# A change to a kernel

A Trainium2 kernel in raw Bass. Each change is traced through the code before it is run; then its result is given, and at the end why.

## The inputs

From the reference program:

~~~python
D_MODEL = 1024
BATCH = 1
SEQ = 1024
DEPTH = 1
HEAD_DIM = D_MODEL // 16
ATTN_HEADS = 8
ATTN_KV_HEADS = 2
ATTN_GROUP = ATTN_HEADS // ATTN_KV_HEADS
ATTN_WIDTH = ATTN_HEADS * HEAD_DIM
KV_WIDTH = ATTN_KV_HEADS * HEAD_DIM
WINDOW = 128
BLOCK = 128
ROPE_THETA = 10000.0
POOL_WINDOWS = (2, 4, 8, 16)
POOL_GROUPS = 4
POOL_WIDTH = D_MODEL - ATTN_WIDTH
POOL_CH = POOL_WIDTH // POOL_GROUPS
MIX_WIDTH = ATTN_WIDTH + POOL_WIDTH
IN_WIDTH = ATTN_WIDTH + 2 * KV_WIDTH + POOL_WIDTH
PEER_HEADS = 8
PEER_N_KEYS = 128
PEER_N_EXPERTS = PEER_N_KEYS * PEER_N_KEYS
PEER_TOPK = 16
PEER_QDIM = 256
PEER_HALF = PEER_QDIM // 2
PEER_CHUNK = 128
DEEPNORM_ALPHA = (2.0 * DEPTH) ** 0.25
DEEPNORM_BETA = (8.0 * DEPTH) ** -0.25
LN_EPS = 1e-5
kernel_name = "hybrid_swa_sink_pool_peer_deepnorm_adaln"
_drawn_inputs = setup_inputs
def setup_inputs(seed: int = 0) -> dict:
    key = jax.random.key(seed)
    ks = jax.random.split(key, 20)
    def nrm(k, shape, s):
        return jax.random.normal(k, shape, jnp.float32) * s
    col_scale = jnp.concatenate([
        jnp.ones((ATTN_WIDTH + KV_WIDTH,), jnp.float32),
        jnp.full((KV_WIDTH + POOL_WIDTH,), DEEPNORM_BETA, jnp.float32)])
    return {
        "x": nrm(ks[0], (BATCH, SEQ, D_MODEL), 1.0),
        "c": nrm(ks[1], (BATCH, D_MODEL), 1.0),
        "w_ada": nrm(ks[2], (DEPTH, D_MODEL, 6 * D_MODEL), 0.1 * D_MODEL ** -0.5),
        "b_ada": nrm(ks[3], (DEPTH, 6 * D_MODEL), 0.02),
        "w_in": nrm(ks[4], (DEPTH, D_MODEL, IN_WIDTH), D_MODEL ** -0.5) * col_scale,
        "attn_sinks": nrm(ks[5], (DEPTH, ATTN_HEADS), 1.0),
        "w_pool": nrm(ks[6], (DEPTH, POOL_GROUPS, POOL_CH, POOL_CH), POOL_CH ** -0.5),
        "pool_scale": 1.0 + nrm(ks[7], (DEPTH, POOL_WIDTH), 0.02),
        "w_out": nrm(ks[8], (DEPTH, MIX_WIDTH, D_MODEL), DEEPNORM_BETA * MIX_WIDTH ** -0.5),
        "ln1_g": 1.0 + nrm(ks[9], (DEPTH, D_MODEL), 0.02),
        "ln1_b": nrm(ks[10], (DEPTH, D_MODEL), 0.02),
        "w_pq": nrm(ks[11], (DEPTH, D_MODEL, PEER_HEADS * PEER_QDIM), D_MODEL ** -0.5),
        "peer_k1": nrm(ks[12], (DEPTH, PEER_N_KEYS, PEER_HALF), PEER_HALF ** -0.5),
        "peer_k2": nrm(ks[13], (DEPTH, PEER_N_KEYS, PEER_HALF), PEER_HALF ** -0.5),
        "peer_u": nrm(ks[14], (DEPTH, PEER_N_EXPERTS, D_MODEL), D_MODEL ** -0.5),
        "peer_v": nrm(ks[15], (DEPTH, PEER_N_EXPERTS, D_MODEL), DEEPNORM_BETA),
        "ln2_g": 1.0 + nrm(ks[16], (DEPTH, D_MODEL), 0.02),
        "ln2_b": nrm(ks[17], (DEPTH, D_MODEL), 0.02),
    }
def setup_inputs(seed=0):
    import zlib
    import numpy as np
    out = dict(_drawn_inputs(seed))
    spreads = {}
    factors = {'attn_sinks': 8.0, 'pool_scale': 3.447, 'ln2_g': 2.86, 'ln2_b': 2.874}
    for name, (base, spread) in spreads.items():
        noise = np.random.default_rng([zlib.crc32(name.encode()), seed]).standard_normal(out[name].shape)
        drawn = base * np.exp(spread * noise) if base else spread * noise
        out[name] = __import__('jax').numpy.asarray(drawn.astype(out[name].dtype))
    for name, factor in factors.items():
        out[name] = (out[name] * factor).astype(out[name].dtype)
    return out
~~~

## The kernel

This version passes the check below. Parts that the changes do not touch are left out, as marked.

~~~python
from contextlib import ExitStack
import concourse.bass as bass
from concourse import mybir
ALU = mybir.AluOpType
ACT = mybir.ActivationFunctionType
AX = mybir.AxisListType
F32 = mybir.dt.float32
F32R = mybir.dt.float32r
BF16 = mybir.dt.bfloat16
U32 = mybir.dt.uint32
P = 128
D = 1024
DC = D // P
SEQ = 1024
TILES = SEQ // P
HD = 64
HALF = HD // 2
HEADS, KV_HEADS = 8, 2
QW, KVW = HEADS * HD, KV_HEADS * HD
POOLS = (2, 4, 8, 16)
PG = len(POOLS)
PW = D - QW
PEER_HEADS, KEYS, TOPK = 8, 128, 16
NQ = 2 * PEER_HEADS
EXPERTS = KEYS * KEYS
ALPHA = 2.0 ** 0.25
EPS = 1e-5
NEG = -1e30
LOWEST = -3.0e38
NB = 512
RECTS = ((0, 2, 16), (2, 8, 5), (8, 16, 1))
CAND = sum((a1 - a0) * w for a0, a1, w in RECTS)
ROW_START = [sum((min(a, a1) - a0) * w for a0, a1, w in RECTS if a > a0) for a in range(TOPK)]
NTH = TOPK - 1
HALF_T = 64
PIECES = SEQ // HALF_T
C_IDENT = 0
C_IOTA = C_IDENT + P
C_START = C_IOTA + P
C_DSTART = C_START + NTH
C_WIDTH = C_DSTART + NTH
M_MASK = 0
M_BAND = M_MASK + 4 * P
M_COS = M_BAND + PG * 3 * P
M_SIN = M_COS + TILES * HALF
M_WIDTH = M_SIN + TILES * HALF
class Chain:
    def __init__(self, eng, sem):
        self.eng, self.sem, self.n = eng, sem, 0
    def step(self, ins):
        ins.then_inc(self.sem, 1)
        self.n += 1
    def wait(self):
        self.eng.wait_ge(self.sem, self.n)
    def link(self, ins):
        self.step(ins)
        self.wait()
    def clear(self):
        self.wait()
        self.eng.sem_clear(self.sem)
        self.n = 0
def modulation(nc, d, keep):
    CH = 6 * D // NB
    RING = 3
    with ExitStack() as ctx:
        sb = lambda n, s, t=F32: ctx.enter_context(nc.sbuf_tensor(n, s, t))
        sem = lambda n: ctx.enter_context(nc.semaphore(n))
        c_col = sb("c_col", [P, DC])
        c_act = sb("c_act", [P, DC])
        c_rep = sb("c_rep", [P, DC, P])
        ones = sb("ones", [1, P])
        bias = sb("bias", [1, RING, NB])
        wada = sb("wada", [P, RING, DC, NB])
        pool_row = sb("pool_row", [PG, P])
        ps = [ctx.enter_context(nc.psum_tensor(f"ps_mod{i}", [P, NB], F32)) for i in range(2)]
        ps_turn = ctx.enter_context(nc.psum_tensor("ps_turn", [P, PG], F32))
        c_in, const_in, silu_done = sem("c_in"), sem("const_in"), sem("silu_done")
        ones_set, rep_ready = sem("ones_set"), sem("rep_ready")
        w_in = [sem(f"wada_in{i}") for i in range(RING)]
        mod_sum, mod_out = sem("mod_sum"), sem("mod_out")
        gate2_out, turned = sem("gate2_out"), sem("pool_turned")
        pool_ready, rows_in = sem("pool_ready"), sem("ada_rows_in")
        block = ctx.enter_context(nc.Block())
        w_view = d["w_ada"].rearrange("a (p j) n -> (a p) j n", j=DC)
        @block.sync
        def _(sp):
            sp.dma_start(c_col[:, :], d["c"].rearrange("a (p j) -> (a p) j", j=DC)).then_inc(c_in, 16)
            for n in range(CH):
                if n >= RING:
                    sp.wait_ge(mod_sum, n - RING + 1)
# ... lines 91 to 97 stand in the diff
        @block.gpsimd
        def _(pool):
            nc.gpsimd.memset(ones[:, :], 1.0).then_inc(ones_set, 1)
        @block.scalar
        def _(act):
            act.dma_start(keep["const"][:, :], d["const"]).then_inc(const_in, 16)
            act.dma_start(keep["mix_const"][:, :], d["mix_const"]).then_inc(keep["mix_in"], 16)
            act.dma_start(pool_row[:, :], d["pool_scale"].rearrange("a (g p) -> (a g) p", p=P)).then_inc(rows_in, 16)
            act.wait_ge(c_in, 16)
            nc.scalar.activation(c_act[:, :], c_col[:, :], ACT.Silu).then_inc(silu_done, 1)
        @block.tensor
        def _(pe):
            pe.wait_ge(const_in, 16)
            pe.wait_ge(rows_in, 16)
            nc.tensor.transpose(ps_turn[:, 0:PG], pool_row[:, :], keep["const"][0:PG, 0:PG]).then_inc(turned, 1)
            pe.wait_ge(rep_ready, 1)
            pe.wait_ge(ones_set, 1)
            for n in range(CH):
                pe.wait_ge(w_in[n % RING], 32 * (n // RING + 1))
                if n >= 2:
                    pe.wait_ge(mod_out, n - 1)
                for j in range(DC):
                    nc.tensor.matmul(ps[n % 2][:, :], c_rep[:, j, :], wada[:, n % RING, j, :], start=(j == 0), stop=False)
                nc.tensor.matmul(ps[n % 2][:, :], ones[:, :], bias[:, n % RING, :],
                                 start=False, stop=True).then_inc(mod_sum, 1)
        @block.vector
        def _(dve):
            dve.wait_ge(silu_done, 1)
            for j in range(DC):
                last = nc.vector.tensor_copy(c_rep[:, j, :], c_act[:, j:j + 1].to_broadcast([P, P]))
            last.then_inc(rep_ready, 1)
            dve.wait_ge(turned, 1)
            nc.vector.tensor_copy(keep["pool_col"][:, :], ps_turn[:, :]).then_inc(pool_ready, 1)
            for n in range(CH):
                dve.wait_ge(mod_sum, n + 1)
                kind = n * NB // D
# ... lines 134 to 143 stand in the diff
        sem = lambda n: ctx.enter_context(nc.semaphore(n))
        ps = lambda n, w: ctx.enter_context(nc.psum_tensor(n, [P, w], F32))
        const, mix_const, mod, h2T = keep["const"], keep["mix_const"], keep["mod"], keep["h2T"]
        ident = const[:, C_IDENT:C_IDENT + P]
        w_in, w_out = keep["w_in"], keep["w_out"]
        w_pool = sb("w_pool", [P, PG, P])
        ln_g, ln_b = sb("ln1_gain", [P, D]), sb("ln1_bias", [P, D])
        sink = sb("sink", [P, HEADS])
        xt, xr = sb("x_tile", [P, D]), sb("x_residual", [P, D])
        h, hT = sb("h_tile", [P, D]), sb("hT", [P, DC, P])
        rot_a, rot_b = sb("rot_a", [P, 10 * HD]), sb("rot_b", [P, 10 * HD])
        qk = sb("qk", [P, 10 * HD])
        qT, kT = sb("qT", [P, 4, P]), sb("kT", [P, 2, P])
        v, pin = sb("v", [P, 2, KVW]), sb("pool_in", [P, 2, PW])
        s = sb("scores", [P, 2, 4, 2 * P])
        pT = sb("probsT", [P, 8, P])
        small = sb("small", [P, 5, HEADS])
        pooledT = rot_a[:, 0:PW]
        mixT = sb("mixT", [P, DC, P])
        y, h2 = sb("y", [P, D]), sb("h2", [P, D])
        stats, mv, rstd = sb("stats", [P, 2, 6]), sb("mean_var", [P, 2]), sb("rstd", [P, 2])
        power = sb("power", [P, 1])
        ps_t, ps_p, ps_s, ps_o = ps("ps_t", 2 * NB), ps("ps_p", 3 * NB), ps("ps_s", 2 * NB), ps("ps_o", NB)
        w_ready, x_in, xr_in, x1_out = sem("mix_rows_in"), sem("x_in"), sem("xr_in"), sem("x1_out")
        zeroed = sem("zeroed")
        h_ready, h_turned, hT_ready, proj_done = sem("h_ready"), sem("h_turned"), sem("hT_ready"), sem("proj_done")
        rope_done, qk_turned, qkT_ready, vp_ready = sem("rope_done"), sem("qk_turned"), sem("qkT_ready"), sem("vp_ready")
        scores_done, s_ready, negm_ready, exp_done = sem("scores_done"), sem("s_ready"), sem("negm_ready"), sem("exp_done")
        rden_ready, probs_ready, pT_done, pT_ready = sem("rden_ready"), sem("probs_ready"), sem("pT_done"), sem("pT_ready")
        pv_done, mixa_ready, pooled_done, pooledT_ready = sem("pv_done"), sem("mixa_ready"), sem("pooled_done"), sem("pooledT_ready")
        y_done, mixb_ready, out_done, out_taken, res_done = (
            sem("y_done"), sem("mixb_ready"), sem("out_done"), sem("out_taken"), sem("res_done"))
        var_ready, rstd_ready, x1_ready, h2_ready = sem("var_ready"), sem("rstd_ready"), sem("x1_ready"), sem("h2_ready")
        h2_turned, h2T_ready = sem("h2_turned"), sem("h2T_ready")
        dve_chain, pool_chain = sem("dve_chain1"), sem("pool_chain1")
        block = ctx.enter_context(nc.Block())
        x_view = d["x"].rearrange("a (t p) n -> (a t) p n", p=P)
        def over_tiles(eng, body):
            body(0)
            body(1)
            with eng.Fori(2, TILES - 1) as i:
                body(i)
            body(TILES - 1)
        first = lambda i: isinstance(i, int) and i == 0
        final_tile = lambda i: isinstance(i, int) and i == TILES - 1
        @block.sync
        def _(sp):
            sp.dma_start(xt[:, :], x_view[0]).then_inc(x_in, 16)
            def store_x1(i):
# ... lines 193 to 204 stand in the diff
            store_x1(TILES - 1)
            sp.wait_ge(x1_out, 16 * TILES)
        @block.gpsimd
        def _(pool):
            nc.gpsimd.memset(kT[:, 0, :], 0.0).then_inc(zeroed, 1)
            nc.gpsimd.memset(v[:, 0, :], 0.0).then_inc(zeroed, 1)
            nc.gpsimd.memset(pin[:, 0, :], 0.0).then_inc(zeroed, 1)
            nc.gpsimd.memset(power[:, :], -0.5).then_inc(zeroed, 1)
            chain = Chain(pool, pool_chain)
            def make_h(i):
                pool.wait_ge(x_in, 16 * i + 16)
                if at_least(i, 1):
                    pool.wait_ge(h_turned, i)
                chain.link(nc.gpsimd.tensor_tensor(h[:, :], xt[:, :], mod[:, 1, :], ALU.mult))
                nc.gpsimd.tensor_tensor(h[:, :], h[:, :], mod[:, 0, :], ALU.add).then_inc(h_ready, 1)
                chain.clear()
            def make_h2(i):
                pool.wait_ge(var_ready, i + 1)
                nc.gpsimd.tensor_tensor(rstd[:, 0:1], rstd[:, 1:2], power[:, :], ALU.pow).then_inc(rstd_ready, 1)
                if at_least(i, 1):
                    pool.wait_ge(h2_turned, i)
                pool.wait_ge(x1_ready, i + 1)
                chain.link(nc.gpsimd.tensor_tensor(h2[:, :], y[:, :], mod[:, 4, :], ALU.mult))
                nc.gpsimd.tensor_tensor(h2[:, :], h2[:, :], mod[:, 3, :], ALU.add).then_inc(h2_ready, 1)
                chain.clear()
            def body(i):
                if not final_tile(i):
                    make_h(i + 1)
                if not first(i):
                    make_h2(i - 1)
            make_h(0)
            over_tiles(pool, body)
            make_h2(TILES - 1)
        @block.scalar
        def _(act):
            for dst, name in ((ln_g, "ln1_g"), (ln_b, "ln1_b")):
                act.dma_start(dst[:, :], d[name].to_broadcast([P, D])).then_inc(w_ready, 16)
            act.dma_start(sink[:, :], d["attn_sinks"].to_broadcast([P, HEADS])).then_inc(w_ready, 16)
            act.dma_start(w_pool[:, :, :], d["w_pool"].rearrange("a g p n -> (a p) g n")).then_inc(w_ready, 16)
            def take_hT(i):
                act.wait_ge(h_turned, i + 1)
                nc.scalar.activation(hT[:, :, :], ps_t[:, :].rearrange("p (j t) -> p j t", t=P), ACT.Copy).then_inc(hT_ready, 1)
            def take_values(i):
                act.wait_ge(proj_done, i + 1)
                nc.scalar.activation(pin[:, 1, :], ps_p[:, 2 * NB:3 * NB], ACT.Copy)
                act.wait_ge(rope_done, i + 1)
                nc.scalar.activation(v[:, 1, :], ps_p[:, QW + KVW:QW + 2 * KVW], ACT.Copy).then_inc(vp_ready, 1)
            def take_h2T(i):
                act.wait_ge(h2_turned, i + 1)
                nc.scalar.activation(h2T[:, :, bass.ds(i * P, P)], ps_t[:, :].rearrange("p (j t) -> p j t", t=P), ACT.Copy).then_inc(h2T_ready, 1)
            def body(i):
# ... lines 256 to 261 stand in the diff
                    act.wait_ge(negm_ready, 2 * i + r + 1)
                    for n in range(4):
                        hd = 4 * r + n
                        nc.scalar.activation(s[:, r, n, :], s[:, r, n, :], ACT.Exp, bias=small[:, 1, hd:hd + 1],
                                             accum_out=small[:, 2, hd:hd + 1])
                    last = nc.scalar.activation(small[:, 3, 4 * r:4 * r + 4], small[:, 3, 4 * r:4 * r + 4], ACT.Exp)
                    last.then_inc(exp_done, 1)
                for r in range(2):
                    act.wait_ge(exp_done, 2 * i + r + 1)
                    act.wait_ge(rden_ready, 2 * i + r + 1)
                    for n in range(4):
                        hd = 4 * r + n
# ... lines 274 to 287 stand in the diff
                    nc.scalar.activation(pin[:, 0, :], pin[:, 1, :], ACT.Copy).then_inc(moved, 1)
                    act.wait_ge(moved, i + 1)
                    take_values(i + 1)
            moved = ctx.enter_context(nc.semaphore("block_moved"))
            take_hT(0)
            take_values(0)
            over_tiles(act, body)
            take_h2T(TILES - 1)
# ... lines 296 to 310 stand in the diff
                for at, src, width in ((0, 0, QW), (QW, QW, 2 * KVW), (2 * NB, QW + 2 * KVW, PW)):
                    for j in range(DC):
                        last = nc.tensor.matmul(ps_p[:, at:at + width], hT[:, j, :], w_in[:, j, src:src + width],
                                                start=(j == 0), stop=(j == DC - 1))
                last.then_inc(proj_done, 1)
            def turn_h2(i):
                pe.wait_ge(h2_ready, i + 1)
                for j in range(DC):
                    last = nc.tensor.transpose(ps_t[:, j * P:(j + 1) * P], h2[:, j * P:(j + 1) * P], ident)
                last.then_inc(h2_turned, 1)
            def body(i):
                pe.wait_ge(rope_done, i + 1)
# ... lines 323 to 329 stand in the diff
                pe.wait_ge(vp_ready, i + 1)
                for g in range(PG):
                    own = M_BAND + (3 * g + (0 if first(i) else 1)) * P
                    prev = M_BAND + (3 * g + 2) * P
                    out = ps_o[:, g * P:(g + 1) * P]
                    nc.tensor.matmul(out, pin[:, 1, g * P:(g + 1) * P], mix_const[:, own:own + P], start=True, stop=False)
# ... lines 336 to 341 stand in the diff
                    for n in range(4):
                        last = nc.tensor.matmul(ps_s[:, n * 2 * P:(n + 1) * 2 * P], qT[HD * r:HD * r + HD, n, :],
                                                kT[HD * r:HD * r + HD, :, :], start=True, stop=True)
                    last.then_inc(scores_done, 1)
                score_round(0)
                pe.wait_ge(pooledT_ready, i + 1)
                for g in range(PG):
                    last = nc.tensor.matmul(ps_o[:, g * P:(g + 1) * P], w_pool[:, g, :],
                                            pooledT[:, g * P:(g + 1) * P], start=True, stop=True)
                last.then_inc(y_done, 1)
                pe.wait_ge(s_ready, 2 * i + 1)
# ... lines 353 to 369 stand in the diff
                        for k in range(2):
# ... lines 371 to 376 stand in the diff
                for half in range(2):
                    for j in range(DC):
# ... lines 379 to 384 stand in the diff
        @block.vector
        def _(dve):
# ... lines 387 to 393 stand in the diff
                cos = mix_const[:, bass.ds(i * HALF + M_COS, HALF)]
                sin = mix_const[:, bass.ds(i * HALF + M_SIN, HALF)]
                ra = rot_a[:, :].rearrange("p (n a c) -> p n a c", a=2, c=HALF)
                rb = rot_b[:, :].rearrange("p (n a c) -> p n a c", a=2, c=HALF)
                qk4 = qk[:, :].rearrange("p (n a c) -> p n a c", a=2, c=HALF)
                for a in range(2):
                    V.tensor_tensor(ra[:, :, a, :], src[:, :, a, :], cos.unsqueeze(1).to_broadcast([P, 10, HALF]), ALU.mult)
                    last = V.tensor_tensor(rb[:, :, a, :], src[:, :, 1 - a, :], sin.unsqueeze(1).to_broadcast([P, 10, HALF]), ALU.mult)
                chain.link(last)
                for a, op in ((0, ALU.subtract), (1, ALU.add)):
                    by_pair = lambda t: t[:, 0:HEADS, a, :].rearrange("p (g j) c -> p g j c", g=2)
                    V.tensor_tensor(qk4[:, 0:HEADS, a, :].rearrange("p (j g) c -> p g j c", g=2), by_pair(ra), by_pair(rb), op)
                    last = V.tensor_tensor(qk4[:, HEADS:, a, :], ra[:, HEADS:, a, :], rb[:, HEADS:, a, :], op)
                last.then_inc(rope_done, 1)
            def scores_and_max(i, r):
                hs = slice(4 * r, 4 * r + 4)
                dve.wait_ge(scores_done, 2 * i + r + 1)
                mask = mix_const[:, M_MASK:M_MASK + 2 * P] if first(i) else mix_const[:, M_MASK + 2 * P:M_MASK + 4 * P]
                V.scalar_tensor_tensor(s[:, r, :, :], ps_s[:, :].rearrange("p (n k) -> p n k", n=4), HD ** -0.5,
                                       mask.unsqueeze(1).to_broadcast([P, 4, 2 * P]), ALU.mult, ALU.add).then_inc(s_ready, 1)
                dve.wait_ge(s_ready, 2 * i + r + 1)
                chain.link(V.tensor_reduce(small[:, 0, hs], s[:, r, :, :], AX.X, ALU.max))
                chain.link(V.tensor_tensor(small[:, 0, hs], small[:, 0, hs], sink[:, hs], ALU.max))
                V.tensor_tensor(small[:, 3, hs], sink[:, hs], small[:, 0, hs], ALU.subtract)
                V.tensor_scalar(small[:, 1, hs], small[:, 0, hs], -1.0, None, ALU.mult).then_inc(negm_ready, 1)
            def denominators(i, r):
                hs = slice(4 * r, 4 * r + 4)
                dve.wait_ge(exp_done, 2 * i + r + 1)
                chain.link(V.tensor_tensor(small[:, 0, hs], small[:, 2, hs], small[:, 3, hs], ALU.add))
                V.reciprocal(small[:, 4, hs], small[:, 0, hs]).then_inc(rden_ready, 1)
            def norm_stats(i):
                dve.wait_ge(res_done, i + 1)
                V.bn_stats(stats[:, 0, :], y[:, 0:NB])
                chain.link(V.bn_stats(stats[:, 1, :], y[:, NB:D]))
                chain.link(V.bn_aggr(mv[:, :], stats[:, :, :]))
                V.tensor_scalar_add(rstd[:, 1:2], mv[:, 1:2], EPS).then_inc(var_ready, 1)
                chain.step(V.scalar_tensor_tensor(y[:, :], y[:, :], mv[:, 0:1], ln_g[:, :], ALU.subtract, ALU.mult))
            def norm_apply(i):
                chain.wait()
                dve.wait_ge(rstd_ready, i + 1)
                V.scalar_tensor_tensor(y[:, :], y[:, :], rstd[:, 0:1], ln_b[:, :], ALU.mult, ALU.add).then_inc(x1_ready, 1)
            def residual(i):
                dve.wait_ge(out_done, i + 1)
                if at_least(i, 1):
                    dve.wait_ge(x1_out, 16 * i)
                V.tensor_tensor(y[:, :], ps_s[:, :], mod[:, 2, :], ALU.mult).then_inc(out_taken, 1)
                dve.wait_ge(out_taken, i + 1)
                dve.wait_ge(xr_in, 16 * i + 16)
# ... lines 442 to 449 stand in the diff
                                keep["pool_col"][:, :].unsqueeze(2).to_broadcast([P, PG, P]), ALU.mult).then_inc(mixb_ready, 1)
                if not first(i):
                    norm_stats(i - 1)
                denominators(i, 0)
                denominators(i, 1)
                if not first(i):
                    norm_apply(i - 1)
                if not final_tile(i):
                    rope(i + 1)
                residual(i)
                chain.clear()
            rope(0)
            over_tiles(dve, body)
            norm_stats(TILES - 1)
            norm_apply(TILES - 1)
def in_pairs(eng, count, body, straight=1):
    for n in range(2 * straight):
        body(n, n % 2)
    with eng.Fori(straight, count // 2 - 1) as m:
        body(2 * m, 0)
        body(2 * m + 1, 1)
    body(count - 2, 0)
    body(count - 1, 1)
def at_least(n, k):
    return not isinstance(n, int) or n >= k
def one(view, n):
    if isinstance(n, int):
        return view[:, n]
    return view[:, bass.ds(n, 1)].rearrange("p m j n -> p (m j) n")
def queries(nc, d, keep):
    with ExitStack() as ctx:
        sb = lambda n, s, t=F32: ctx.enter_context(nc.sbuf_tensor(n, s, t))
        sem = lambda n: ctx.enter_context(nc.semaphore(n))
        ps = lambda n, w: ctx.enter_context(nc.psum_tensor(n, [P, w], F32))
        const, h2T, h_part = keep["const"], keep["h2T"], (keep["h_hi"], keep["h_lo"])
        ident = const[:, C_IDENT:C_IDENT + P]
        k_rows, keysT = sb("key_rows", [P, 2, P]), sb("keysT", [P, 2, P])
        w_raw = sb("wq_raw", [P, 2, DC, P])
        w_part = (sb("wq_hi", [P, 2, DC, P], F32R), sb("wq_lo", [P, 2, DC, P], F32R))
        qT = sb("queriesT", [P, 2, SEQ])
        score = sb("score_rows", [P, 2, TILES, P])
        ps_q = [ps(f"ps_q{e}", 2 * NB) for e in range(2)]
        ps_s = [ps(f"ps_s{e}", 2 * NB) for e in range(2)]
        keys_in, keys_turned, keysT_ready = sem("keys_in"), sem("keys_turned"), sem("keysT_ready")
        hi_ready, lo_ready = sem("h2_hi_ready"), sem("h2_lo_ready")
        w_in = [sem(f"wq_in{e}") for e in range(2)]
        whi_ready, wlo_ready = sem("wq_hi_ready"), sem("wq_lo_ready")
        q_done, qT_ready, s_done, s_ready = sem("q_done"), sem("qT_ready"), sem("s_done"), sem("s_rows_ready")
        stored = [sem(f"scores_stored{e}") for e in range(2)]
        block = ctx.enter_context(nc.Block())
        w_view = d["w_pq"].rearrange("a (j p) (m n) -> (a p) m j n", p=P, n=P)
        s_view = d["scores_keep"].rearrange("t p (m k) -> p m t k", k=KEYS)
        @block.sync
        def _(sp):
            sp.dma_start(k_rows[:, 0, :], d["peer_k1"].rearrange("a k c -> (a k) c")).then_inc(keys_in, 16)
            sp.dma_start(k_rows[:, 1, :], d["peer_k2"].rearrange("a k c -> (a k) c")).then_inc(keys_in, 16)
            def body(n, e):
                if at_least(n, 2):
                    sp.wait_ge(wlo_ready, n - 1)
                sp.dma_start(w_raw[:, e, :, :], one(w_view, n)).then_inc(w_in[e], 16)
            in_pairs(sp, NQ, body)
        @block.gpsimd
        def _(pool):
            def body(n, e):
                pool.wait_ge(s_ready, n + 1)
                pool.wait_ge(keys_in, 32)
                pool.dma_start(one(s_view, n), score[:, e, :, :]).then_inc(stored[e], 16)
            in_pairs(pool, NQ, body)
            for e in range(2):
                pool.wait_ge(stored[e], 16 * PEER_HEADS)
        @block.scalar
        def _(act):
            def w_hi(n, e):
                act.wait_ge(w_in[e], 8 * (n - e) + 16)
                if at_least(n, 2):
                    act.wait_ge(q_done, n - 1)
                nc.scalar.activation(w_part[0][:, e, :, :], w_raw[:, e, :, :], ACT.Copy).then_inc(whi_ready, 1)
            def body(n, e):
                if not isinstance(n, int) or n < NQ - 1:
                    w_hi(n + 1, 1 - e)
                act.wait_ge(q_done, n + 1)
                if at_least(n, 2):
                    act.wait_ge(s_done, n - 1)
                nc.scalar.activation(qT[:, e, :], ps_q[e][:, :], ACT.Copy).then_inc(qT_ready, 1)
            act.wait_ge(keys_turned, 1)
            nc.scalar.activation(keysT[:, :, :], ps_s[0][:, 0:2 * P].rearrange("p (a k) -> p a k", a=2), ACT.Copy).then_inc(keysT_ready, 1)
            w_hi(0, 0)
            for j in range(DC):
                nc.scalar.activation(h_part[0][:, j, :], h2T[:, j, :], ACT.Copy).then_inc(hi_ready, 1)
            in_pairs(act, NQ, body)
        @block.tensor
        def _(pe):
# ... lines 542 to 546 left out
            def key_scores(n, e):
                pe.wait_ge(qT_ready, n + 1)
                if at_least(n, 2):
# ... lines 550 to 553 left out
            def body(n, e):
# ... lines 555 to 558 left out
                if at_least(n, 2):
                    pe.wait_ge(qT_ready, n - 1)
                for half in range(2):
                    k = 0
                    for a, b in ((0, 0), (1, 0), (0, 1)):
                        if fresh and half == 0 and a == 1:
                            pe.wait_ge(wlo_ready, 1)
                        for j in range(DC):
                            if fresh and half == 0 and (a, b) != (1, 0):
                                pe.wait_ge(hi_ready if b == 0 else lo_ready, j + 1)
                            last = nc.tensor.matmul(ps_q[e][:, half * NB:(half + 1) * NB], w_part[a][:, e, j, :],
                                                    h_part[b][:, j, half * NB:(half + 1) * NB], start=(k == 0), stop=(k == 3 * DC - 1))
# ... lines 571 to 577 left out
        def _(dve):
            V = nc.vector
            def w_lo(n, e):
                dve.wait_ge(whi_ready, n + 1)
                if at_least(n, 2):
                    dve.wait_ge(q_done, n - 1)
                V.tensor_tensor(w_part[1][:, e, :, :], w_raw[:, e, :, :], w_part[0][:, e, :, :].bitcast(F32), ALU.subtract).then_inc(wlo_ready, 1)
            def rows_out(n, e):
                dve.wait_ge(s_done, n + 1)
                if at_least(n, 2):
                    dve.wait_ge(stored[e], 8 * (n - e))
                V.tensor_copy(score[:, e, :, :], ps_s[e][:, :].rearrange("p (t k) -> p t k", k=P)).then_inc(s_ready, 1)
            def body(n, e):
                if not isinstance(n, int) or n < NQ - 1:
                    w_lo(n + 1, 1 - e)
                if at_least(n, 1):
                    rows_out(n - 1, 1 - e)
            w_lo(0, 0)
            for j in range(DC):
# ... lines 597 to 600 left out
def routing(nc, d, keep):
# ... lines 602 to 606 left out
    with ExitStack() as ctx:
        sb = lambda n, s, t=F32: ctx.enter_context(nc.sbuf_tensor(n, s, t))
        sem = lambda n: ctx.enter_context(nc.semaphore(n))
        ps = lambda n, w: ctx.enter_context(nc.psum_tensor(n, [P, w], F32))
        const, h_part = keep["const"], (keep["h_hi"], keep["h_lo"])
# ... lines 612 to 614 left out
        gates = [keep["h2T"][:, :, :].rearrange("p j n -> p (j n)").rearrange("p (k t) -> p k t", t=HALF_T),
# ... lines 616 to 643 left out
        uT = (sb("uT_hi", [P, 2, DC, P], F32R), sb("uT_lo", [P, 2, DC, P], F32R))
        hid = sb("hid", [P, 2, SEQ])
        ps_u, ps_g = ps("ps_u", 2 * NB), ps("ps_gate", 2 * NB)
        ps_h = [ps(f"ps_h{e}", 2 * NB) for e in range(2)]
# ... lines 648 to 703 left out
        def _(pool):
            def load_scores(i):
                pool.dma_start(sc[:, :, :].rearrange("p n k -> p (n k)"), d["scores_keep"][i]).then_inc(scores_in, 16)
            def gate_unit(tile, unit):
                slot = unit % 2
                n = tile * UNITS + unit
                if at_least(n, 2):
# ... lines 711 to 727 left out
        def _(act):
            def u_hi(e, step, fresh=False):
                act.wait_ge(u_turned, step + 1)
                nc.scalar.activation(uT[0][:, e, :, :], ps_u[:, :].rearrange("p (j k) -> p j k", k=P), ACT.Copy).then_inc(uhi_ready, 1)
            def lo_rows(tile, unit):
                slot = unit % 2
                act.wait_ge(same_ready, tile * UNITS + unit + 1)
                for t in range(UNIT):
                    tok = slice(unit * UNIT + t, unit * UNIT + t + 1)
                    last = nc.scalar.activation(hot2[:, slot, t, 1, :], same[:, slot, t, :], ACT.Copy, scale=gate_part[1][:, tok])
                last.then_inc(lo_hot_ready, 1)
            def pair(i, c, step0, tile, units, unit0):
# ... lines 740 to 742 left out
                for e in range(2):
# ... lines 744 to 752 left out
                    if at_least(step, 2):
# ... lines 754 to 767 left out
            def take_routes(i):
                act.wait_ge(route_turned, i + 1)
                nc.scalar.activation(routeT[:, :, :], ps_g[:, 0:3 * P].rearrange("p (n t) -> p n t", t=P), ACT.Copy).then_inc(routeT_ready, 1)
# ... lines 771 to 774 left out
        def _(pe):
            def turn(e, step):
                pe.wait_ge(u_in[e], 8 * (step - e) + 16)
                if at_least(step, 1):
                    pe.wait_ge(ulo_ready, step)
                for j in range(DC):
                    last = nc.tensor.transpose(ps_u[:, j * P:(j + 1) * P], u_raw[:, e, j * P:(j + 1) * P], ident)
                last.then_inc(u_turned, 1)
            def hidden(e, step, quarter):
                half = quarter // 2
                if quarter == 0:
                    pe.wait_ge(ulo_ready, step + 1)
                    if at_least(step, 2):
                        pe.wait_ge(gelu_done, step - 1)
                products = [(a, b, j) for a, b in ((0, 0), (0, 1), (1, 0)) for j in range(DC)]
                for n in range(quarter % 2 * len(products) // 2, (quarter % 2 + 1) * len(products) // 2):
                    a, b, j = products[n]
                    last = nc.tensor.matmul(ps_h[e][:, half * NB:(half + 1) * NB], uT[a][:, e, j, :],
                                            h_part[b][:, j, half * NB:(half + 1) * NB],
# ... lines 794 to 796 left out
            def gate_unit(tile, unit):
# ... lines 798 to 801 left out
                for t in range(UNIT):
                    if t % (UNIT // FILLS) == 0 and at_least(n, 1):
# ... lines 804 to 821 left out
            def turn_routes(i):
                pe.wait_ge(route_ready, i + 1)
                if at_least(i, 1):
# ... lines 825 to 832 left out
        def _(dve):
# ... lines 834 to 941 left out
            def hot_rows(tile, unit):
# ... lines 943 to 945 left out
                if at_least(n, 2):
# ... lines 947 to 954 left out
            def take_gates(tile, unit):
                half, n = unit // (UNITS // 2), tile * UNITS + unit
                if unit % (UNITS // 2) == 0 and at_least(tile, 1):
                    dve.wait_ge(stored[half], 16 * tile)
                for f in range(FILLS):
                    dve.wait_ge(gate_done, FILLS * n + f + 1)
                    at = (unit * UNIT + f * UNIT // FILLS) % HALF_T
                    sums = ps_g[:, f * NB:(f + 1) * NB].rearrange("p (t a k) -> p k t a", a=2, k=KEYS)
# ... lines 963 to 997 left out
def outputs(nc, d, keep):
    G4 = 4
    GROUPS = KEYS // G4
    with ExitStack() as ctx:
        sb = lambda n, s, t=F32: ctx.enter_context(nc.sbuf_tensor(n, s, t))
        sem = lambda n: ctx.enter_context(nc.semaphore(n))
        ps = lambda n, w: ctx.enter_context(nc.psum_tensor(n, [P, w], F32))
        acc = keep["acc"]
# ... lines 1006 to 1010 left out
        ps_a = [ps(f"ps_a{e}", 2 * NB) for e in range(2)]
        ps_y = [ps(f"ps_y{b}", NB) for b in range(4)]
# ... lines 1013 to 1036 left out
        def _(sp):
            def body(g, slot):
                for e in range(G4):
                    step, raw, pr = G4 * g + e, e % 2, e // 2
                    if at_least(step, 2):
                        sp.wait_ge(gated, step - 1)
                    sp.dma_start(hid[:, raw, :], one2(hid_view, step)).then_inc(h_in[raw], 16)
                    if e % 2 == 0:
                        if at_least(g, 1):
# ... lines 1046 to 1048 left out
                    if at_least(step, 2):
# ... lines 1050 to 1084 left out
        def _(act):
            def body(g, slot):
                for e in range(G4):
                    step, raw = G4 * g + e, e % 2
                    act.wait_ge(v_in[raw], 16 * (2 * g + e // 2) + 16)
                    if at_least(g, 2) and e == 0:
                        act.wait_ge(y_done, (g - 1) * YP)
                    nc.scalar.activation(v_part[0][:, slot, e, :], v_raw[:, raw, :], ACT.Copy).then_inc(vhi_ready, 1)
                    act.wait_ge(gated, step + 1)
                    nc.scalar.activation(a_part[0][:, slot, e, :], ps_a[raw][:, :], ACT.Copy).then_inc(ahi_ready, 1)
            in_pairs(act, GROUPS, body)
            act.wait_ge(alo_ready, KEYS)
            for n in range(TILES + 1):
                if n < TILES:
# ... lines 1099 to 1101 left out
                    nc.scalar.activation(ps_a[n % 2][:, :], x1_rows[n // 2][:, n % 2, :], ACT.Copy, scale=ALPHA).then_inc(x1_scaled, 1)
                if n:
# ... lines 1104 to 1106 left out
                    nc.scalar.activation(acc[:, t, :], acc[:, t, :], ACT.Copy, scale=rstd[:, t, 0:1]).then_inc(scaled, 1)
        @block.tensor
        def _(pe):
            def body(g, slot):
                pe.wait_ge(alo_ready, G4 * g + G4)
                pe.wait_ge(vlo_ready, G4 * g + G4)
                for t in range(TILES):
                    if t >= 2 or at_least(g, 1):
                        pe.wait_ge(y_added, g * YP + 2 * t - 2)
                    for half in range(2):
                        n = 0
                        for e in range(G4):
                            for a, b in ((0, 0), (0, 1), (1, 0)):
                                last = nc.tensor.matmul(ps_y[(2 * t + half) % 4][:, :], a_part[a][:, slot, e, t * P:(t + 1) * P],
                                                        v_part[b][:, slot, e, half * NB:(half + 1) * NB],
# ... lines 1122 to 1126 left out
        def _(dve):
            V = nc.vector
            def add_out(g, q):
                t, half = q // 2, q % 2
                dve.wait_ge(y_done, g * YP + q + 1)
                if q == 0 and at_least(g, 1):
                    dve.wait_ge(y_added, g * YP)
                dst = acc[:, t, half * NB:(half + 1) * NB]
                if at_least(g, 1):
# ... lines 1136 to 1138 left out
            def body(g, slot):
                for e in range(G4):
# ... lines 1141 to 1143 left out
                    if at_least(step, 2):
# ... lines 1145 to 1147 left out
                    for q in range(BESIDE[e], BESIDE[e + 1]):
                        if at_least(g, 1):
# ... lines 1150 to 1152 left out
                for q in range(BESIDE[G4], YP):
                    if at_least(g, 1):
                        add_out(g - 1, q)
            chain = Chain(dve, dve_chain)
            def norm(t):
# ... lines 1158 to 1161 left out
                V.bn_stats(stats[:, t, 0, :], z[:, 0:NB])
                chain.link(V.bn_stats(stats[:, t, 1, :], z[:, NB:D]))
# ... lines 1164 to 1179 left out
def build(nc, d):
# ... lines 1181 to 1185 left out
    keep = {}
    with ExitStack() as ctx:
        sb = lambda n, s, t=F32: ctx.enter_context(nc.sbuf_tensor(n, s, t))
        keep["h2T"] = keep["acc"] = sb("h2T_then_sums", [P, DC, SEQ])
        with nc.sbuf_tensor("const", [P, C_WIDTH], F32) as const:
            keep["const"] = const
            with ExitStack() as mix:
                msb = lambda n, s: mix.enter_context(nc.sbuf_tensor(n, s, F32))
                keep["mod"], keep["pool_col"] = msb("mod", [P, 6, D]), msb("pool_col", [P, PG])
                keep["w_in"], keep["w_out"] = msb("w_in", [P, DC, QW + 2 * KVW + PW]), msb("w_out", [P, DC, D])
                keep["mix_const"] = msb("mix_const", [P, M_WIDTH])
                keep["mix_in"] = mix.enter_context(nc.semaphore("mix_weights_in"))
                modulation(nc, d, keep)
                mixing(nc, d, keep)
            with nc.sbuf_tensor("h_hi", [P, DC, SEQ], F32R) as h_hi, nc.sbuf_tensor("h_lo", [P, DC, SEQ], F32R) as h_lo:
                keep["h_hi"], keep["h_lo"] = h_hi, h_lo
                queries(nc, d, keep)
                routing(nc, d, keep)
        outputs(nc, d, keep)
_INS = ['x', 'c', 'w_ada', 'b_ada', 'w_in', 'attn_sinks', 'w_pool', 'pool_scale', 'w_out', 'ln1_g', 'ln1_b',
        'w_pq', 'peer_k1', 'peer_k2', 'peer_u', 'peer_v', 'ln2_g', 'ln2_b']
def shape_constants():
# ... lines 1208 to 1216 left out
    for g, w in enumerate(POOLS):
        own = (s <= t) & (t - s < w)
        prev = t + P - s < w
        first = np.where(own, 1.0 / np.minimum(t + 1, w), 0.0) - (s == t)
        for n, band_of in enumerate((first, own / w - (s == t), prev / w)):
# ... lines 1222 to 1251 left out
~~~

## The check

Each version is built for the chip and then run in the instruction-level simulator with its race detector on. The run must end, and the outputs must be finite and agree with the reference within bounds. A version can fail by a data race, a semaphore race, a deadlock, NaN or inf, wrong values, a read of memory that it has not written, or a refusal by the build. The simulator fills memory that was never written with NaN and refuses most reads of bytes that still belong to an earlier tile. The race detector takes semaphore waits and drains, with what follows from them, as order. Queue order serves between TensorE's matmuls and transposes, except in the row-tile case below; on another engine it does not order a compute instruction's write after an earlier compute instruction's read, whatever the distance. It also counts as data races, when nothing orders them, two engines on one PSUM bank and 32-partition quadrant, reads included; two matmuls from different row tiles of one tiling mode into one bank and quadrant; and two Pool instructions in which different Q7 cores both read or both write the same 16 partitions, the cores being counted from each operand's start partition. A wait on an engine's compute instruction covers its earlier compute instructions. Most reads of SBUF or PSUM bytes last written under another tensor's name are refused, padding included.

## Change 1, to the kernel above

~~~diff
--- before.py
+++ after.py
@@ -91,7 +91,8 @@
                 sp.dma_start(wada[:, n % RING, :, :],
                              w_view[:, :, n * NB:(n + 1) * NB]).then_inc(w_in[n % RING], 16)
                 sp.dma_start(bias[:, n % RING, :], d["b_ada"][:, n * NB:(n + 1) * NB]).then_inc(w_in[n % RING], 16)
-            load_mix_weights(sp, d, keep)
+                if n >= RING and n - RING < DC:
+                    load_mix_weights(sp, d, keep, n - RING)
             sp.wait_ge(mod_out, CH)
             sp.dma_start(d["gate2_keep"], keep["mod"][:, 5, :]).then_inc(gate2_out, 16)
             sp.wait_ge(gate2_out, 16)
@@ -134,10 +135,9 @@
                 one = 0.0 if kind in (0, 3) else 1.0
                 at = (n * NB) % D
                 nc.vector.tensor_scalar_add(keep["mod"][:, kind, at:at + NB], ps[n % 2][:, :], one).then_inc(mod_out, 1)
-def load_mix_weights(sp, d, keep):
-    ready = keep["mix_in"]
-    sp.dma_start(keep["w_in"][:, :, :], d["w_in"].rearrange("a (j p) n -> (a p) j n", p=P)).then_inc(ready, 16)
-    sp.dma_start(keep["w_out"][:, :, :], d["w_out"].rearrange("a (j p) n -> (a p) j n", p=P)).then_inc(ready, 16)
+def load_mix_weights(sp, d, keep, j):
+    for name in ("w_in", "w_out"):
+        sp.dma_start(keep[name][:, j, :], d[name].rearrange("a (j p) n -> (a p) j n", p=P)[:, j, :]).then_inc(keep["mix_in"], 16)
 def mixing(nc, d, keep):
     with ExitStack() as ctx:
         sb = lambda n, s, t=F32: ctx.enter_context(nc.sbuf_tensor(n, s, t))
@@ -193,12 +193,12 @@
                 sp.wait_ge(x1_ready, i + 1)
                 sp.dma_start(d["x1_keep"][i], y[:, :]).then_inc(x1_out, 16)
             def body(i):
+                if not final_tile(i):
+                    sp.wait_ge(h_ready, i + 1)
+                    sp.dma_start(xt[:, :], x_view[i + 1]).then_inc(x_in, 16)
                 if not first(i):
                     sp.wait_ge(res_done, i)
                 sp.dma_start(xr[:, :], x_view[i]).then_inc(xr_in, 16)
-                if not final_tile(i):
-                    sp.wait_ge(h_ready, i + 1)
-                    sp.dma_start(xt[:, :], x_view[i + 1]).then_inc(x_in, 16)
                 if not first(i):
                     store_x1(i - 1)
             over_tiles(sp, body)
@@ -256,6 +256,8 @@
                 act.wait_ge(qk_turned, i + 1)
                 nc.scalar.activation(qT[:, :, :], ps_t[:, 0:4 * P].rearrange("p (j t) -> p j t", t=P), ACT.Copy)
                 nc.scalar.activation(kT[:, 1, :], ps_t[:, 4 * P:5 * P], ACT.Copy).then_inc(qkT_ready, 1)
+                act.wait_ge(pooled_done, i + 1)
+                nc.scalar.activation(pooledT[:, :], ps_o[:, :], ACT.Copy).then_inc(pooledT_ready, 1)
                 if not final_tile(i):
                     take_hT(i + 1)
                 for r in range(2):
@@ -274,14 +276,17 @@
                         last = nc.scalar.activation(s[:, r, n, :], s[:, r, n, :], ACT.Copy, scale=small[:, 4, hd:hd + 1])
                     last.then_inc(probs_ready, 1)
                 for r in range(2):
-                    act.wait_ge(pT_done, 2 * i + r + 1)
-                    if r or not first(i):
-                        act.wait_ge(pv_done, 2 * i + r)
-                    nc.scalar.activation(pT[:, :, :], ps_t[:, :].rearrange("p (j t) -> p j t", t=P), ACT.Copy).then_inc(pT_ready, 1)
+                    for f in range(2):
+                        n = 4 * i + 2 * r + f
+                        act.wait_ge(pT_done, n + 1)
+                        if r or not first(i):
+                            act.wait_ge(pv_done, n - 1)
+                        nc.scalar.activation(pT[:, 4 * f:4 * f + 4, :], ps_t[:, f * NB:(f + 1) * NB].rearrange("p (j t) -> p j t", t=P),
+                                             ACT.Copy).then_inc(pT_ready, 1)
+                act.wait_ge(pv_done, 4 * i + 4)
+                nc.scalar.activation(mixT[:, 0:4, :], ps_o[:, :].rearrange("p (j t) -> p j t", t=P), ACT.Copy).then_inc(mixa_ready, 1)
                 if not first(i):
                     take_h2T(i - 1)
-                act.wait_ge(pv_done, 2 * i + 2)
-                nc.scalar.activation(mixT[:, 0:4, :], ps_o[:, :].rearrange("p (j t) -> p j t", t=P), ACT.Copy).then_inc(mixa_ready, 1)
                 if not final_tile(i):
                     nc.scalar.activation(kT[:, 0, :], kT[:, 1, :], ACT.Copy)
                     nc.scalar.activation(v[:, 0, :], v[:, 1, :], ACT.Copy)
@@ -296,15 +301,16 @@
         @block.tensor
         def _(pe):
             pe.wait_ge(zeroed, 4)
-            pe.wait_ge(keep["mix_in"], 48)
+            pe.wait_ge(keep["mix_in"], 16 * (1 + 2 * DC))
             pe.wait_ge(w_ready, 64)
-            def project(i):
+            def turn_h(i):
                 pe.wait_ge(h_ready, i + 1)
                 if at_least(i, 1):
                     pe.wait_ge(qkT_ready, i)
                 for j in range(DC):
                     last = nc.tensor.transpose(ps_t[:, j * P:(j + 1) * P], h[:, j * P:(j + 1) * P], ident)
                 last.then_inc(h_turned, 1)
+            def project(i):
                 if at_least(i, 1):
                     pe.wait_ge(vp_ready, i)
                 pe.wait_ge(hT_ready, i + 1)
@@ -323,7 +329,7 @@
                 if at_least(i, 2):
                     pe.wait_ge(h2T_ready, i - 1)
                 elif i == 1:
-                    pe.wait_ge(pT_ready, 2)
+                    pe.wait_ge(pT_ready, 4)
                 for j in range(4):
                     nc.tensor.transpose(ps_t[:, j * P:(j + 1) * P], qk[:, j * P:(j + 1) * P], ident)
                 nc.tensor.transpose(ps_t[:, 4 * P:5 * P], qk[:, QW:QW + KVW], ident).then_inc(qk_turned, 1)
@@ -336,6 +342,8 @@
                     last = nc.tensor.matmul(out, pin[:, 0, g * P:(g + 1) * P], mix_const[:, prev:prev + P], start=False, stop=True)
                 last.then_inc(pooled_done, 1)
                 pe.wait_ge(qkT_ready, i + 1)
+                if not final_tile(i):
+                    turn_h(i + 1)
                 if not first(i):
                     pe.wait_ge(out_taken, i)
                 def score_round(r):
@@ -353,17 +361,15 @@
                 score_round(1)
                 if not final_tile(i):
                     project(i + 1)
-                for r in range(2):
-                    pe.wait_ge(probs_ready, 2 * i + r + 1)
-                    if r:
-                        pe.wait_ge(pT_ready, 2 * i + 1)
-                    for n in range(8):
+                def turn_probs(r, f):
+                    if f == 0:
+                        pe.wait_ge(probs_ready, 2 * i + r + 1)
+                    for n in range(4 * f, 4 * f + 4):
                         last = nc.tensor.transpose(ps_t[:, n * P:(n + 1) * P], s[:, r, n // 2, (n % 2) * P:(n % 2 + 1) * P], ident)
                     last.then_inc(pT_done, 1)
-                    if r == 0:
-                        pe.wait_ge(mixb_ready, i + 1)
-                    pe.wait_ge(pT_ready, 2 * i + r + 1)
-                    for n in range(4):
+                def mix_values(r, f):
+                    pe.wait_ge(pT_ready, 4 * i + 2 * r + f + 1)
+                    for n in range(2 * f, 2 * f + 2):
                         hd = 4 * r + n
                         at = HD * (hd % 2)
                         out = ps_o[at:at + HD, (hd // 2) * P:(hd // 2 + 1) * P]
@@ -371,6 +377,15 @@
                             last = nc.tensor.matmul(out, v[:, k, r * HD:(r + 1) * HD], pT[:, 2 * n + k, :],
                                                     start=(k == 0), stop=(k == 1))
                     last.then_inc(pv_done, 1)
+                turn_probs(0, 0)
+                turn_probs(0, 1)
+                pe.wait_ge(mixb_ready, i + 1)
+                mix_values(0, 0)
+                turn_probs(1, 0)
+                mix_values(0, 1)
+                turn_probs(1, 1)
+                mix_values(1, 0)
+                mix_values(1, 1)
                 if not first(i):
                     turn_h2(i - 1)
                 pe.wait_ge(mixa_ready, i + 1)
@@ -379,6 +394,7 @@
                         last = nc.tensor.matmul(ps_s[:, half * NB:(half + 1) * NB], mixT[:, j, :],
                                                 w_out[:, j, half * NB:(half + 1) * NB], start=(j == 0), stop=(j == DC - 1))
                 last.then_inc(out_done, 1)
+            turn_h(0)
             project(0)
             over_tiles(pe, body)
             turn_h2(TILES - 1)
@@ -387,7 +403,7 @@
             chain = Chain(dve, dve_chain)
             V = nc.vector
             dve.wait_ge(w_ready, 64)
-            dve.wait_ge(keep["mix_in"], 48)
+            dve.wait_ge(keep["mix_in"], 16 * (1 + 2 * DC))
             def rope(i):
                 dve.wait_ge(proj_done, i + 1)
                 src = ps_p[:, 0:10 * HD].rearrange("p (n a c) -> p n a c", a=2, c=HALF)
@@ -442,8 +458,6 @@
                 V.scalar_tensor_tensor(y[:, :], xr[:, :], ALPHA, y[:, :], ALU.mult, ALU.add).then_inc(res_done, 1)
             def body(i):
                 scores_and_max(i, 0)
-                dve.wait_ge(pooled_done, i + 1)
-                V.tensor_copy(pooledT[:, :], ps_o[:, :]).then_inc(pooledT_ready, 1)
                 scores_and_max(i, 1)
                 dve.wait_ge(y_done, i + 1)
                 V.tensor_tensor(mixT[:, 4:8, :], ps_o[:, :].rearrange("p (g t) -> p g t", g=PG),
~~~

### Trace

1. Hunks in order.
 - SP in `modulation`: the two bulk weight loads become 8 pairs, issued at n = 3..10.
 - `load_mix_weights`: one row block j of `w_in` and `w_out` per call, each +16 on `mix_in`.
 - SP in `mixing`: the `xt` load moves ahead of the `res_done` wait and the `xr` load.
 - ACT: it now takes `pooledT` from `ps_o`.
 - ACT: `pT` is copied in halves (4 per tile), and the `mixT[0:4]` copy moves ahead of `take_h2T(i - 1)`.
 - PE: `mix_in` target is now 16 * 17; `project` splits into `turn_h` and `project`; the i == 1 wait becomes `pT_ready` 4; `turn_h(i + 1)` moves before the scores; probabilities and values interleave in halves of `ps_t`.
 - DVE: `mix_in` target changes; the `pooledT` copy and its `pooled_done` wait go.

2. Weight loads. CH = 6 * 1024 / 512 = 12. `n >= RING and n - RING < DC` holds for n = 3..10, so j = 0..7. That is 16 DMAs giving 256, plus 16 from `mix_const`, so 272 = 16 * (1 + 16). Both waiters use the full total, so no partial count is trusted. Every j block is filled, with matching [128, width] shapes on both sides. These buffers are not used by `modulation`.

3. SP order. Is `xt` overwritten too early? `sp.wait_ge(h_ready, i + 1)` follows Pool's `make_h(i)` reads. At i = 0: `h_ready` 1, load tile 1, then Pool's `make_h(1)` sees `x_in` 32. Could SP block Pool? In a middle trip, the load of tile i+1 follows `store_x1(i - 2)`, which needs `x1_ready` i-1 from DVE body i-1. That is reached without PE body i. `xr` keeps its `res_done` wait. No cycle here.

4. `pooledT` on ACT. It is `rot_a[:, 0:PW]`, also written and read by DVE's `rope`. ACT has waited on `qk_turned` i+1, and PE got there through `rope_done` i+1, so `rope(i)`'s reads are finished. `rope(i + 1)` follows `dve.wait_ge(y_done, i + 1)`, which follows PE's reads and `pooledT_ready`. The `ps_o` read follows `pooled_done`, and PE's next `ps_o` writes wait on `pooledT_ready`. ACT may read PSUM. Pool matmuls need `vp_ready` i+1, given in the previous ACT body, so no deadlock. DVE's lost `pooled_done` wait is replaced by `y_done`, which comes later on PE.

5. `turn_h(i + 1)`. It writes both banks of `ps_t` after `qkT_ready` i+1, which covers ACT's reads of the qk transposes. Its `h_ready` i+2 comes from Pool's `make_h(i + 1)`, needing `h_turned` i+1, already given. `take_hT(i + 1)` overwrites `hT`; `h_turned` i+2 is later on PE than `project(i)`, so the old reads are covered. `project(i + 1)` waits on `hT_ready` before `turn_probs`. On tile 7 there is no `turn_h`, and `qkT_ready` 8 protects `ps_t`.

6. Half counts. ACT uses n = 4i + 2r + f and waits on `pT_done` n+1 and `pv_done` n-1. Tile 0: n = 2 needs `pv_done` 1, which is `mix_values(0, 0)`, the reader of `pT[0:4]`. n = 3 needs 2, the reader of the other half. Tile 1: n = 4 needs 3, tile 0's `mix_values(1, 0)`. Tile 7's last is n = 31, `pT_done` 32, `pv_done` 30. On PE, `turn_probs(1, 0)` rewrites bank 0 after `mix_values(0, 0)` waited on `pT_ready` 4i+1; `turn_probs(1, 1)` rewrites bank 1 after 4i+2. No cycle. ACT's `mixT` copy waits on 4i+4, after every value product.

7. Carry copies. `kT[:, 0]` and `v[:, 0]` are overwritten after `pv_done` 4i+4, beyond all PE readers; the `moved` wait covers the copies.

8. ACT reorder. Before, `take_h2T(i - 1)` preceded `mixa_ready`, so `mixa_ready` i+1 implied that ACT had read tile i-1 out of `ps_t`. Now `mixa_ready` comes first. Who relied on that? Bodies 2..7 wait `h2T_ready` i-1 before the qk transposes, covering tile i-2. Body 1 waits on `pT_ready` 4, and body 0 turns no h2. Within body i, `turn_h2(i - 1)` follows `pT_ready` 4i+4. These are closed.

9. The last use: after `over_tiles`, PE runs `turn_h2(TILES - 1)`. Its only wait is `pe.wait_ge(h2_ready, i + 1)`, i.e. 8. It writes all of `ps_t`, last written by `turn_h2(6)` in body 7 and read by ACT's `take_h2T(6)`. Does `h2_ready` 8 imply that read?
 - `h2_ready` 8 comes from Pool's `make_h2(7)`, after `var_ready` 8, `h2_turned` 7 and `x1_ready` 8.
 - Those DVE increments follow `res_done` 8, from `residual(7)`, after `out_done` 8, `x1_out` 112 and `xr_in` 128.
 - `out_done` 8 follows PE's `mixa_ready` 8, from ACT's `mixT` copy, now issued before `take_h2T(6)`.
 - `h2_turned` 7 is PE's own increment. The stores and loads on SP depend on `x1_ready`, `h_ready` and `res_done`.
 - ACT's `take_h2T(6)` increments only `h2T_ready` to 7, and no printed PE wait asks for 7; body 7 asked for 6. The tile-7 guard `not final_tile(i)` skips the later ACT increments.
 So PE's final transposes and ACT's read of the same two `ps_t` banks, all quadrants, are unordered. The Trainium skill's PSUM page calls a TensorE write against a ScalarE read on one bank and quadrant a collision, and asks for a semaphore by bank. The long DVE/Pool path between them makes real overlap unlikely, but it is no order.

10. The remaining places, `mixT`, `s`, `qk` and the `ps_o` groups, keep a covering wait (`out_done`, `scores_done`, `y_done`, `mixb_ready`). No new buffer is added and operands stay legal. The values themselves look right.

11. The sole fault is step 9: the missing order between `take_h2T(6)` and `turn_h2(7)` on `ps_t`, present on every schedule for a detector that takes waits and drains, with what follows from them, as order between two engines. The forecast is a data race at the end of `mixing`.

Verdict before the run: it fails with a data race (chance of passing: 5 in 100).

### Result

The version failed with a data race.

~~~text
PsumBankConflict: PSUM bank conflict (core 0): PE WRITE(ps_t) and the earlier Activation READ(ps_t) both use PSUM bank 0, partitions 0-31, and nothing orders them: the earlier instruction is Activation instruction #268 and engine PE is only synchronized with Activation instructions through #267.
Prior Instruction I-691 : ACT Activation wait:S[h2_turned]>=7 out=[dt.float32@h2T_then_sums_set+768:[[8192, 128], [1024, 8], [1, 128]]] in=[dt.float32@ps_t_set:[[1024, 128], [1, 1024]], 0, 1, 0] func=ActivationFunctionType.Copy  update:S[h2T_ready]++1
Current Instruction I-1248 :  PE Matmult wait:S[h2_ready]>=8 out=[dt.float32@ps_t_set:[[1024, 128], [1, 128]]] in=[dt.float32@const_set:[[286, 128], [1, 128]], dt.float32@h2_set:[[1024, 128], [1, 128]]] start_tensor_calc=True stop_tensor_calc=True is_transpose=True tile_size=(128, 128) tile_position=(0, 0) 
~~~

## Trying a fix

Step 9 found this fault. PE's I-1248, waiting for `h2_ready` 8, is the first transpose of the final `turn_h2(TILES - 1)`; ACT's I-691, waiting for `h2_turned` 7, is `take_h2T(6)`, which raises `h2T_ready` to 7. PE needs that count before rewriting `ps_t`.

~~~diff
--- before.py
+++ after.py
@@ -398,4 +398,5 @@
             project(0)
             over_tiles(pe, body)
+            pe.wait_ge(h2T_ready, TILES - 1)
             turn_h2(TILES - 1)
         @block.vector
~~~

`take_h2T(0)` through `take_h2T(6)` raise `h2T_ready` to 7, so the wait puts ACT's last read before the final transposes. ACT needs only `h2_turned` 7, given in PE's body 7, so no cycle arises; `take_h2T(7)` follows these transposes. Earlier bodies have `h2T_ready` i - 1 or `pT_ready` 4. The remaining risk is a second race hidden by this stop, in the left-out lines or the later phases. Chance of passing: 90 in 100.

The patched version passed the check.

The run confirms that `pe.wait_ge(h2T_ready, TILES - 1)` cures the race, and the check finds no second fault behind it; the patched version was not run on a chip. One sentence before the run is too wide: body 0 has neither the `h2T_ready` nor the `pT_ready` 4 wait, and needs none, as no `h2` has been turned by then and `project(0)` has waited on `hT_ready` 1. The order added is the one that was missing. It gives up only the freedom of the final transposes to start before `take_h2T(6)` is done, and every part of the change stays. Putting `take_h2T(i - 1)` back ahead of the `mixT` copy would restore the cover too, but it would take back that part of the change.

## Why change 1 failed

The deciding rule is in the check: two engines on one PSUM bank and quadrant need an order, reads included. Before the change, `take_h2T(6)` stood ahead of the `mixT[:, 0:4, :]` copy in ACT's body 7, so PE's wait for `mixa_ready` 8 covered that read. On a chip (not run) the hazard is real if the two overlap, but a long residual and norm path lies between, so harm is unclear.

The trace in hindsight. The forecast was right. Step 9 decided it: it saw that body 7 asks `h2T_ready` for only 6, and that the path back from `h2_ready` 8 holds no ACT completion later than the `mixT` copy. Step 8 found the reorder that removed the cover.

Recounted: 16 × 17 = 272 for `mix_in`, `pv_done` 30 for n = 31, and `x1_out` 112; these stand. Step 10 closes several buffers in one line without counts; the patched version leaves those lines as they are and passes, so for the simulator those doubts are settled.

To carry over. When an engine's access to a shared PSUM bank is moved after the increment that another engine waits on, recheck each later access by another engine to the same bank and quadrant, and especially one after the loop, which no wait in a next body guards. A shared SBUF tensor asks the same where one of the two accesses is a write.
